# A change to a kernel

A Trainium2 kernel in Tile. Each change is traced through the code before it is run; then its result is given, and at the end why.

## The inputs

From the reference program:

~~~python
D_MODEL = 1024
BATCH = 1
SEQ = 512
DEPTH = 2
EPS = 1e-6
MLA_HEADS = 4
MLA_NOPE = 128
MLA_ROPE = 64
MLA_V = 128
MLA_Q_RANK = 384
MLA_KV_RANK = 256
MLA_ROPE_BASE = 10000.0
Q_BLOCK = 128
GLA_HEADS = 4
GLA_DK = 32
GLA_DV = 64
GLA_GATE_RANK = 16
GLA_GATE_NORM = 16.0
GLA_CHUNK = 64
RET_HEADS = 4
RET_DK = 32
RET_DV = 64
RET_CHUNK = 64
RET_ROPE_BASE = 10000.0
D_MIX = MLA_HEADS * MLA_V + GLA_HEADS * GLA_DV + RET_HEADS * RET_DV
IN_SIZES = (MLA_Q_RANK, MLA_KV_RANK, MLA_ROPE,
            GLA_HEADS * GLA_DK, GLA_HEADS * GLA_DK, GLA_HEADS * GLA_DV, GLA_GATE_RANK, GLA_HEADS * GLA_DV,
            RET_HEADS * RET_DK, RET_HEADS * RET_DK, RET_HEADS * RET_DV, RET_HEADS * RET_DV)
D_IN = sum(IN_SIZES)
D_FF = 2816
CONV_W = 3
DEPTH_2 = 1
HEAD_DIM = 64
BRANCH_WIDTH = D_MODEL // 2
A_GROUPS = ((128, 1), (512, 4), (2048, 16))
A_HEADS = BRANCH_WIDTH // HEAD_DIM
B_HEADS = BRANCH_WIDTH // HEAD_DIM
B_KV_HEADS = B_HEADS // 4
M_HEADS = 4
N_MEM = 256
def setup_inputs(seed=0):
    out = dict(first_inputs(seed))
    for name, value in second_inputs(seed + 1).items():
        if name != "x":
            out[name + "_2"] = value
    return out
def setup_inputs(seed=0):
    import zlib
    import numpy as np
    out = dict(_drawn_inputs(seed))
    spreads = {}
    factors = {'mla_q_norm': 3.836,
     'gla_b_gate': 8.0,
     'gla_out_norm': 7.28,
     'ret_out_norm': 7.267,
     'ffn_norm': 2.8,
     'ffn_conv_b': 3.773,
     'q_norm_2': 8.0,
     'k_norm_2': 8.0,
     'g_mem_2': 4.842}
    for name, (base, spread) in spreads.items():
        noise = np.random.default_rng([zlib.crc32(name.encode()), seed]).standard_normal(out[name].shape)
        drawn = base * np.exp(spread * noise) if base else spread * noise
        out[name] = __import__('jax').numpy.asarray(drawn.astype(out[name].dtype))
    for name, factor in factors.items():
        out[name] = (out[name] * factor).astype(out[name].dtype)
    return out
~~~

## The kernel

This version passes the check below. Parts that the changes do not touch are left out, as marked.

~~~python
import math
from contextlib import ExitStack
import numpy as np
import concourse.bass as bass
import concourse.tile as tile
from concourse import mybir
F32 = mybir.dt.float32
F32R = mybir.dt.float32r
I32 = mybir.dt.int32
AF = mybir.ActivationFunctionType
OP = mybir.AluOpType
AX = mybir.AxisListType.X
PSUM = bass.MemoryType.PSUM
S = 512
D = 1024
EPS = 1e-6
NEG = -1e30
FF = 2816
NP_FF = FF // 128
CHUNKS = ((0, 6), (6, 12), (12, 17), (17, 22))
MASKED = (8, 4, 2, 1, 0)
GBUFS = 43
DBANKS = 3
PACE = dict(
    rank2=11.0,
    rank1=4.0,
    in1=6.0,
    in2=5.0,
    kr2=4.0,
    kr1=9.0,
    gate1=12.5,
    gate2=6.0,
    gla=1.3,
    mix1=1.5,
    mix2=5.0,
    mix3=0.75,
    ret1=2.0,
    ret2=1.0,
    mla=0.9,
    ffn1=5.0,
    ffn2=5.0,
# ... lines 42 to 47 stand in the diff
    com4=1.5,
    com5=1.25,
    op=1.0,
    gqa1=0.88,
    gqa2=1.5,
    cross=2.0,
)
SIZES1 = (384, 256, 64, 128, 128, 256, 16, 256, 128, 128, 256, 256)
OFF1 = [0]
for _s in SIZES1:
    OFF1.append(OFF1[-1] + _s)
(CQ, CKV, KR, GQ, GK, GV, GLR, GG, RQ, RK, RV, RG) = OFF1[:12]
def _span(a, n):
    return list(range(a, a + n))
BQ2 = 4608
MQ2 = BQ2 + 768
GA2 = MQ2 + 512
MG2 = GA2 + 1536
PAIRED = [64 * h + d for i in range(4) for h in (i, i + 4) for d in range(64)]
ROPE64 = _span(0, 16) + _span(32, 16) + _span(16, 16) + _span(48, 16)
SWAP32 = _span(16, 16) + _span(0, 16)
def weight_groups():
    g = []
    for l in range(2):
        k8 = _span(0, D)
        def win(tag, cols):
            g.append(((l, tag), "w_in", l, k8, cols))
# ... lines 75 to 98 left out
        for c, (a, b) in enumerate(CHUNKS):
# ... lines 100 to 113 left out
    def two(tag, name, rows, cols):
        n = len(cols) // 256
        for i in range(n):
            g.append(((2, tag, i), name, 0, rows, cols[256 * i:256 * i + 256]))
    two("km", "w_mem_kv_2", k8, _span(0, 512))
    two("vm", "w_mem_kv_2", k8, _span(512, 512))
    for gi in range(3):
        for j, n in enumerate("qkv"):
            order = ROPE64 if n != "v" else range(64)
            two(f"a{n}{gi}", "w_in_2", k8, [1536 * j + 512 * gi + 64 * h + d for h in range(8) for d in order])
# ... lines 124 to 140 left out
def sub_groups():
    for key, name, l, rows, cols in weight_groups():
        kt = len(rows) // 128
        n = -(-kt * len(cols) // WMAX)
        step = -(-kt // n)
        for k in range(0, kt, step):
            yield key, k, name, l, rows[128 * k:128 * min(k + step, kt)], cols
def group_table():
    table, order, off = {}, [], 0
    for key, k, name, l, rows, cols in sub_groups():
        kt = len(rows) // 128
        assert kt * len(cols) <= WMAX
        order.append((off, k, kt, len(cols)))
        table.setdefault(key, []).append(len(order) - 1)
        off += 128 * kt * len(cols)
    return table, order
def pack_weights(inputs):
    parts = []
    for key, k, name, l, rows, cols in sub_groups():
        w = inputs[name][l][rows][:, cols]
        kt = len(rows) // 128
        parts.append(np.ascontiguousarray(w.reshape(kt, 128, len(cols)).transpose(1, 0, 2)).reshape(-1))
# ... lines 163 to 166 left out
def pack_vecs(inputs):
    cols, where, n = [], {}, 0
    def add(key, v):
        nonlocal n
        t = v.shape[0] // 128
        cols.append(v.reshape(t, 128).T)
# ... lines 173 to 175 left out
        for name, _ in vec_specs():
# ... lines 177 to 183 left out
    return np.ascontiguousarray(np.concatenate(cols, axis=1)), where
def shape_constants():
    f = np.float32
    cols, where, n = [], {}, 0
    def add(key, a):
        nonlocal n
        a = np.ascontiguousarray(np.asarray(a, dtype=f).reshape(128, -1))
        cols.append(a)
# ... lines 192 to 231 left out
    am0 = [np.abs(128 * t + q - (w + k)) <= 64 for t, w in ((0, 0), (1, 64), (3, 256))]
    add("am0", np.where(np.stack(am0, axis=1), 0.0, NEG))
    add("am1", np.where(np.abs(p[:, None] - p[None, :]) <= 64, 0.0, NEG))
    add("am2", np.where(p[:, None] // 32 == p[None, :] // 32, 0.0, NEG))
# ... lines 236 to 239 left out
    add("bc", c.reshape(4, 128, 64).transpose(1, 0, 2))
    add("bs", sn.reshape(4, 128, 64).transpose(1, 0, 2))
    add("sel", (p[:, None] % 32 < 16) & (p[:, None] % 8 == np.arange(512)[None, :] // 64))
    where["block1"] = n1
    return np.concatenate(cols, axis=1), where
class TileList:
    def __init__(self, tiles, per=0):
        self.tiles, self.per = tiles, per
# ... lines 248 to 289 left out
class Prog:
    def __init__(self, tc, ctx, aps, vec_at, cst_at, stop=None):
# ... lines 292 to 295 left out
        pool = lambda name, bufs, **k: ctx.enter_context(tc.tile_pool(name=name, bufs=bufs, **k))
# ... lines 297 to 306 left out
        self.T4 = [slice(t * 128, t * 128 + 128) for t in range(4)]
# ... lines 308 to 317 left out
        nc.scalar.activation(wr, warm, AF.Exp)
        ps = self.bank("warm")
        for _ in range(7):
# ... lines 321 to 326 left out
        self.ident = self.const(self.spool, "ident")
    def const(self, pool, key):
        a, n = self.cst_at[key]
        t = pool.tile([128, n], F32, name="c_" + key)
        self.nc.sync.dma_start(t, self.aps["cst"][:, a:a + n])
        return t
    def vec(self, key, i=0, n=1):
        a, _ = self.vec_at[key]
        return self.vecs[:, a + i:a + i + n]
    def gt(self, name, shape=(128, S), dtype=F32):
        return self.gp.tile(list(shape), dtype, name=name, tag="g", bufs=GBUFS)
# ... lines 338 to 342 left out
    def bank(self, name, shape=(128, S)):
        return self.psd.tile(list(shape), F32, name=name, tag="d", bufs=DBANKS)
    def mbank(self, name, shape=(128, S)):
        return self.psd.tile(list(shape), F32, name=name, tag="m", bufs=8 - DBANKS)
    def load(self, last):
        nc = self.nc
        while self.li <= min(last, len(self.order) - 1):
            off, k, kt, mc = self.order[self.li]
            n = kt * mc
            st = self.wst.tile([128, n], F32, name="wst", tag="wst")
            src = self.aps["w"]
            nc.sync.dma_start(st, bass.AP(tensor=src.tensor, offset=src.offset + off, ap=[[n, 128], [1, n]]))
            self.staged[self.li] = st
            self.li += 1
    def split_weight(self, i):
# ... lines 358 to 369 left out
        nc.scalar.activation(hi, s3, AF.Copy)
# ... lines 371 to 391 left out
        ps = [self.bank("ps") for _ in ws]
# ... lines 393 to 404 left out
        per = 512 // mc
        nb = -(-len(toks) // per)
        ps = [self.bank("pt", (128, per, mc)) for _ in range(nb)]
# ... lines 408 to 418 left out
        for _ in gen:
# ... lines 420 to 433 left out
        for _ in range(3):
# ... lines 435 to 447 left out
        ps = self.mbank("tsq", (128, 4, 128))
# ... lines 449 to 455 left out
        ps = self.mbank("rows", (128, 4, 128))
# ... lines 457 to 485 left out
    def sumsq(self, tiles, gain=None):
# ... lines 487 to 497 left out
    def layer(self, l):
        nc, T4, f, fill = self.nc, self.T4, self.f, self.fill
# ... lines 500 to 510 left out
        self.R, self.Rt = self.rstd(acc, D, "R", wait=PACE["in2"])
# ... lines 512 to 514 left out
        bc = [TileList([self.gt(n, dtype=F32R) for _ in range(4)]) for n in ("bch", "bcl")]
# ... lines 516 to 527 left out
        ps, pg = {}, {}
# ... lines 529 to 575 left out
        nc.scalar.activation(e, z, AF.Tanh, scale=0.5)
# ... lines 577 to 666 left out
    def rope64(self, out, ps, CR, SR, n=128, view=None):
# ... lines 668 to 675 left out
    def gla(self, l, bc):
        nc, c, z, T4, f = self.nc, self.c, self.z, self.T4, self.f
# ... lines 678 to 685 left out
        nc.scalar.activation(ea, ea, AF.Exp, scale=-1.0)
# ... lines 687 to 707 left out
        def factors(li, hs):
# ... lines 709 to 714 left out
            nc.vector.tensor_sub(v(d), v(b), v(b)[:, :, 1:2, 0:1].to_broadcast([128, nb, 2, hs]))
            nc.scalar.activation(v(d)[:, :, 0], v(d)[:, :, 0], AF.Exp, scale=-1.0)
            nc.scalar.activation(v(d)[:, :, 1], v(d)[:, :, 1], AF.Exp)
# ... lines 718 to 723 left out
        nc.scalar.activation(eb, b, AF.Exp)
        kd = self.gt("kd")
        b3 = b.rearrange("p (t i) -> p t i", t=4)
        nc.vector.tensor_sub(kd.rearrange("p (t i) -> p t i", t=4), b3[:, :, 127:].to_broadcast([128, 4, 128]), b3)
        nc.scalar.activation(kd, kd, AF.Exp)
# ... lines 729 to 731 left out
        f(PACE["gate2"])
        states = None
        for li, hs in enumerate(seq):
# ... lines 735 to 737 left out
            if li == 1:
                kps = self.mbank("kps")
# ... lines 740 to 742 left out
                nc.scalar.activation(kdt[:, :384], kps[:, :384], AF.Copy)
# ... lines 744 to 746 left out
            ps = [self.mbank("lv", (128, 4, 64)) for h in range(4)]
# ... lines 748 to 750 left out
            for t in range(4):
                for j0 in range(0, 128, step):
                    c0 = (j0 + off) % 64
                    a = t * 128 + j0
                    for h in range(4):
                        hp = slice(32 * h, 32 * h + 32)
                        nc.tensor.matmul(ps[h][j0:j0 + w, t, c0:c0 + w], ke[hp, a:a + w], qe[hp, a + off:a + off + w],
                                         start=True, stop=True, tile_position=(32 * h, j0))
            f(4 * PACE["gla"])
            for h in range(4):
                if hs == 64:
                    nc.scalar.activation(A[h][:64, :, 64:], ps[h][:64], AF.Copy)
                elif hs >= 16:
                    for j0 in range(0, 128, step):
                        r, cs = slice(j0, j0 + hs), slice(j0 % 64 + hs, j0 % 64 + 2 * hs)
                        nc.scalar.activation(D[h][r, :, cs], ps[h][r, :, cs], AF.Copy)
                else:
                    mi = MASKED.index(hs)
                    mk = c["gmask"][:, mi * 64:mi * 64 + 64].bitcast(I32)
                    nc.vector.copy_predicated(D[h], mk[:, None, :].to_broadcast([128, 4, 64]), ps[h])
            if hs == 0:
                for h in range(4):
                    for r in (slice(0, 64), slice(64, 128)):
                        nc.scalar.activation(A[h][r, :, r], D[h][r], AF.Copy)
        self.mix_out(l, "gg", "gla_out_norm", A, z["gv"], states, qg, bc, 0)
    def states(self, kdt, v, dec):
        nc, c = self.nc, self.c
        st = [None] + [self.gt("st", (128, 256)) for _ in range(3)]
        u = self.mbank("U", (128, 3, 64))
        for t in range(3):
            nc.gpsimd.memset(st[t + 1], 0.0)
            for h in range(4):
                hp = slice(32 * h, 32 * h + 32)
                nc.tensor.matmul(u[hp, t], kdt(t)[:, hp], v[t][:, 64 * h:64 * h + 64], start=True, stop=True)
        for t in range(3):
            for h in range(4):
                hp, cs = slice(32 * h, 32 * h + 32), slice(64 * h, 64 * h + 64)
                if t == 0:
                    nc.vector.tensor_copy(st[1][hp, cs], u[hp, 0])
                else:
                    nc.vector.scalar_tensor_tensor(st[t + 1][hp, cs], st[t][hp, cs], dec(t)[hp], u[hp, t],
                                                   op0=OP.mult, op1=OP.add)
        return st
    def mix_out(self, l, gkey, nkey, A, v, st, qg, bc, b0):
# ... lines 795 to 797 left out
        for tp in range(2):
            o = self.mbank("o", (128, 2, 256))
            first = True
            for j in range(2):
                t = 2 * tp + j
                if t:
                    nc.tensor.matmul(o[:, j], qg[:, t * 128:t * 128 + 128], st[t], start=first, stop=True,
                                     skip_group_check=True)
                    first = False
            for j in range(2):
                t = 2 * tp + j
                for h in range(4):
                    hd = slice(64 * h, 64 * h + 64)
                    for r in (slice(0, 64), slice(64, 128)):
# ... lines 812 to 815 left out
            nc.vector.tensor_reduce(v2[:, 8 * tp:8 * tp + 8], sq.rearrange("p (g d) -> p g d", g=8), AX, OP.add)
            os.append(o)
            f(PACE["mix1"])
        nc.vector.tensor_scalar(v2, v2, 1.0 / 64, EPS, op0=OP.mult, op1=OP.add)
# ... lines 820 to 822 left out
        for tp in range(2):
            y = self.gt("oy", (128, 2, 256))
            g8 = lambda x: x.rearrange("p t (h d) -> p (t h) d", h=4)
            nc.vector.tensor_mul(g8(y), g8(os[tp]), r[:, 8 * tp:8 * tp + 8, None].to_broadcast([128, 8, 64]))
            nc.vector.scalar_tensor_tensor(y, self.z[gkey][tp], 0.5, y, op0=OP.mult, op1=OP.mult)
            ys.append(y)
        f(PACE["mix2"])
        for pr in range(2):
            ps = self.mbank("oT", (128, 4, 128))
            for t in range(4):
                nc.tensor.transpose(ps[:, t, :], ys[t // 2][:, t % 2, 128 * pr:128 * pr + 128], self.ident)
            self.split(bc[0].tiles[b0 + pr], bc[1].tiles[b0 + pr], ps.rearrange("p t i -> p (t i)"),
                       self.vec((l, nkey), pr))
            f(PACE["mix3"])
    def ret(self, l, bc, late, more):
        nc, c, z, T4, f = self.nc, self.c, self.z, self.T4, self.f
# ... lines 839 to 841 left out
        for t in range(3):
            nc.vector.tensor_mul(kd[:, T4[t]].rearrange("p (h d) -> p h d", h=4),
                                 rqk[t][:, 128:].rearrange("p (h d) -> p h d", h=4),
                                 c["rkd"][:, :, None].to_broadcast([128, 4, 32]))
        qk = []
        for i in range(2):
            ps = self.mbank("rT")
# ... lines 849 to 851 left out
            nc.scalar.activation(t, ps, AF.Copy)
# ... lines 853 to 855 left out
        f(PACE["ret1"])
        st = self.states(lambda t: kd[:, T4[t]], z["rv"], lambda t: c["rdec"])
        qd = self.gt("qd")
        nc.vector.tensor_mul(qd.rearrange("p (t i) -> p t i", t=4), rq.rearrange("p (t i) -> p t i", t=4),
                             c["rqd"][:, None, :].to_broadcast([128, 4, 128]))
        A = []
        rd = c["rd"].rearrange("p (h i) -> p h i", h=4)
        ps = [self.mbank("rsc", (128, 4, 128)) for _ in range(4)]
        for t in range(4):
            for h in range(4):
                hp = slice(32 * h, 32 * h + 32)
                nc.tensor.matmul(ps[h][:, t, :], rk[hp, T4[t]], rq[hp, T4[t]], start=True, stop=True)
        for h in range(4):
            a = self.gt("rA", (128, 4, 128))
            nc.vector.tensor_mul(a, ps[h], rd[:, h:h + 1, :].to_broadcast([128, 4, 128]))
            A.append(a)
        f(4 * PACE["ret2"])
# ... lines 873 to 875 left out
        self.mix_out(l, "rg", "ret_out_norm", A, z["rv"], st, qd, bc, 2)
# ... lines 877 to 883 left out
    def mla(self, l, ya):
        nc, c, z, T4, f = self.nc, self.c, self.z, self.T4, self.f
# ... lines 886 to 890 left out
        scale = (128 + 64) ** -0.5
        P, PT, O, ST = {}, {}, {}, {}
        def score(i, u):
            qt, h = u
            nk = 128 * (qt + 1)
            if h == 0:
                ST[qt] = [self.small("sm", (4,)) for _ in range(4)]
            mx, ng, l1, _ = ST[qt]
            s = self.mbank("s")
# ... lines 900 to 905 left out
            nc.vector.tensor_tensor_reduce(p[:, :nk], s[:, :nk], c["causal"][:, 512 - nk:], 1.0, -3e38,
                                           OP.add, OP.max, mx[:, h:h + 1])
            nc.vector.tensor_scalar(ng[:, h:h + 1], mx[:, h:h + 1], -scale, None, op0=OP.mult)
            nc.scalar.activation(p[:, :nk], p[:, :nk], AF.Exp, bias=ng[:, h:h + 1], scale=scale,
                                 accum_out=l1[:, h:h + 1])
        def turn(i, u):
            qt, h = u
            nk = 128 * (qt + 1)
            pp = self.mbank("pp")
            for kt in range(qt + 1):
                nc.tensor.transpose(pp[:, T4[kt]], P[u][:, T4[kt]], self.ident)
            PT[u] = self.gt("pt")
            nc.scalar.activation(PT[u][:, :nk], pp[:, :nk], AF.Copy)
        def value(i, u):
            qt, h = u
            if h == 0:
                O[qt] = self.mbank("o", (128, 4, 128))
            for kt in range(qt + 1):
                nc.tensor.matmul(O[qt][:, h, :], PT[u][:, T4[kt]], v[kt][:, T4[h]], start=kt == 0, stop=kt == qt)
        def close(i, u):
# ... lines 926 to 932 left out
            nc.vector.tensor_mul(on, O[qt], rl[:, :, None].to_broadcast([128, 4, 128]))
# ... lines 934 to 936 left out
            nc.vector.tensor_scalar(ss, ss, 1.0 / 128, EPS, op0=OP.mult, op1=OP.add)
            tt = self.rsqrt(ss, "mr", (4,))
            nc.vector.tensor_mul(on, on, tt[:, :, None].to_broadcast([128, 4, 128]))
# ... lines 940 to 944 left out
        def turn_out(qt):
            yt = self.mbank("yt", (128, 4, 128))
# ... lines 947 to 950 left out
        self.skew(units, ((0, score), (2, turn), (3, value), (3, close), (6, put)), PACE["mla"])
# ... lines 952 to 958 left out
    def ffn(self, l):
# ... lines 960 to 965 left out
        for ci, (a, b) in enumerate(CHUNKS):
            fh = [self.gt("fh", dtype=F32R) for _ in range(b - a)]
            fl = [self.gt("fl", dtype=F32R) for _ in range(b - a)]
            for m in range(a, b):
                g = self.up_pair(l, m, R_at, fh[m - a], fl[m - a])
                if m == 0:
                    self.fill.add("up", g)
                    self.fill.credit = 0.0
                    self.f(PACE["ffn1"])
                    R_at["R"], _ = self.rstd(acc, D, "R", wait=PACE["ffn2"])
# ... lines 976 to 988 left out
    def up_pair(self, l, m, R_at, fh, fl):
        nc = self.nc
        ps = {}
# ... lines 992 to 995 left out
        ap = self.cst1.tile([128, S + 2], F32, name="apad", tag="apad", bufs=2)
# ... lines 997 to 999 left out
        nc.vector.tensor_scalar(cv, ap[:, 2:], self.vec((l, "ffn_conv_w2"), m), self.vec((l, "ffn_conv_b"), m),
                                op0=OP.mult, op1=OP.add)
        nc.vector.scalar_tensor_tensor(cv, ap[:, 1:S + 1], self.vec((l, "ffn_conv_w1"), m), cv,
                                       op0=OP.mult, op1=OP.add)
        nc.vector.scalar_tensor_tensor(cv, ap[:, 0:S], self.vec((l, "ffn_conv_w0"), m), cv,
                                       op0=OP.mult, op1=OP.add)
        nc.scalar.activation(cv, cv, AF.Silu)
        nc.vector.tensor_mul(cv, cv, R)
        nc.vector.tensor_mul(cv, cv, ps[1])
        self.split(fh, fl, cv)
    def run(self):
        nc, tc = self.nc, self.tc
        with tc.tile_pool(name="c1", bufs=1) as c1:
            self.cst1 = c1
            self.c = {k: self.const(c1, k) for k in self.cst_at["block1"] if k not in ("ident", "c64", "s64")}
            for l in range(2):
                self.layer(l)
                if self.stop == (l, "mix"):
                    break
                self.ffn(l)
                if self.stop == (l, "ffn"):
                    break
        if self.stop:
            nc.sync.dma_start(self.aps["out"].rearrange("t (k p) -> p k t", p=128), self.x)
            return
        with tc.tile_pool(name="c2", bufs=1) as c2:
            self.cst1 = c2
# ... lines 1027 to 1033 stand in the diff
        nc.vector.tensor_scalar(self.hb, self.vec("b_merge_2", 0, 24), 0.5, None, op0=OP.mult)
        self.z = {}
        self.norm2()
        for gi in range(3):
            fill.add(f"a{gi}", self.window_dense(gi))
        fill.add("b", self.gqa_dense())
        fill.add("ga", self.gate2("ga"))
        fill.add("mq", self.cross_dense())
        fill.add("gb", self.gate2("gb"))
        og, st = [], []
        self.stats = self.cst1.tile([128, 3, 4, 16], F32, name="stats")
# ... lines 1045 to 1051 stand in the diff
        fill.need("ga")
        opa = self.operand("ga", oa)
        merged = [self.gp.tile([128, 4, S], F32, name="mg", tag="g4", bufs=2) for _ in range(2)]
        self.merged = [merged[m // 4][:, m % 4] for m in range(8)]
        for i in range(4):
            fill.add(("br", 0, i), self.branch(0, i, opa))
        fill.add("gm", self.gate2("gm"))
        ob = self.gqa()
        fill.need("gb")
        opb = self.operand("gb", ob)
        for i in range(4):
            fill.add(("br", 1, i), self.branch(1, i, opb))
        fill.need("mq")
        om = self.cross()
        fill.need("gm")
        opm = self.operand("gm", om)
        for i in range(4):
            fill.add(("br", 2, i), self.branch(2, i, opm))
            if i == 1:
                fill.add("res", self.residual())
        fill.need()
        self.finish()
    def memory(self):
        nc = self.nc
        mt = [self.gt("mt", (128, 2, 256)) for _ in range(4)]
# ... lines 1077 to 1079 left out
        mh, ml = (self.gp.tile([128, 8, 256], F32R, name=n, tag="g4", bufs=2) for n in ("mh", "ml"))
        for k in range(8):
            self.split(mh[:, k], ml[:, k], mk[k], self.vec("g_mem_2", k))
# ... lines 1083 to 1086 left out
        def gen():
            for i in range(2):
                def ev(m, ps):
                    nc.vector.tensor_mul(km[i][:, m], ps[:, :256], R[:, :256])
                yield from self.dense((2, "km", i), mh, ml, 8, ev, n=256)
            for i in range(2):
                def ev(t, ps):
                    nc.scalar.activation(self.vm[t][:, 256 * i:256 * i + 256], ps, AF.Copy, scale=Rt[:, t:t + 1])
                yield from self.dense_tok((2, "vm", i), mh, ml, 8, ev, self.T4[:2])
        self.fill.add("mem", gen())
    def norm2(self):
# ... lines 1098 to 1104 left out
        f(PACE["pre1"])
        s1 = self.tok_sums(self.sumsq(xs), 1)
        f(PACE["pre2"])
        s2 = self.tok_sums(self.sumsq(xs, lambda k: self.vec("final_norm", k)), 1)
        nc.vector.tensor_scalar(s1, s1, 1.0 / D, EPS, op0=OP.mult, op1=OP.add)
# ... lines 1110 to 1112 left out
        nc.vector.tensor_scalar(s2, s2, 1.0 / D, EPS, op0=OP.mult, op1=OP.add)
# ... lines 1114 to 1116 left out
        self.Rt = self.cst1.tile([128, 4], F32, name="Rt2")
        nc.vector.tensor_copy(self.Rt, r2.rearrange("p t g -> p (t g)"))
        self.R = self.cst1.tile([128, S], F32, name="R2")
        nc.scalar.activation(self.R, self.rows(r2), AF.Copy)
# ... lines 1121 to 1124 left out
        nc.scalar.activation(R1, self.rows(r1), AF.Copy)
        for k in range(8):
            nc.vector.scalar_tensor_tensor(xs[k], xs[k], self.vec("final_norm", k), R1, op0=OP.mult, op1=OP.mult)
    def window_dense(self, gi):
        nc, T4, z = self.nc, self.T4, self.z
        r = (1, 4, 16)[gi]
# ... lines 1131 to 1133 left out
        for n, dst in (("q", q), ("k", k)):
            for i in range(2):
                def ev(m, ps):
                    self.rope64(dst[2 * i + m], ps, self.CR, self.SR, view=(flat, perm) if gi else None)
                yield from self.dense((2, f"a{n}{gi}", i), self.xh, self.xl, 8, ev)
        v = [self.gt("av") for _ in range(4)]
        vo = []
        if gi == 0:
            for i in range(2):
                def ev(t, ps):
                    nc.scalar.activation(v[t][:, 256 * i:256 * i + 256], ps, AF.Copy, scale=self.Rt[:, t:t + 1])
                yield from self.dense_tok((2, f"av{gi}", i), self.xh, self.xl, 8, ev, T4)
# ... lines 1146 to 1149 left out
        else:
            def turned(pr, vt):
                def go():
                    pv = self.mbank("pv")
                    for t in range(4):
                        nc.tensor.transpose(pv[:, T4[t]], vt[:, T4[t]], self.ident)
                    nc.scalar.activation(v[pr], pv, AF.Copy)
                return go
            for i in range(2):
# ... lines 1159 to 1162 left out
                yield from self.dense((2, f"av{gi}", i), self.xh, self.xl, 8, ev)
        z[f"a{gi}"] = q, k, v, vo
    def window(self, gi):
        nc, c, T4 = self.nc, self.c, self.T4
        scale = 64 ** -0.5
        q, k, v, vo = self.z[f"a{gi}"]
        if gi < 2:
            og = self.gp.tile([128, 4, S], F32, name="og", tag="g4", bufs=2)
            og = [og[:, i] for i in range(4)]
        else:
            og = [self.gt("og") for _ in range(4)]
        st = self.stats[:, 0] if gi == 0 else self.cst1.tile([128, 4, 16], F32, name="stat", tag="stat", bufs=2)
        mx, sm = st[:, :, :8], st[:, :, 8:]
        PP, PT, O = {}, {}, {}
        half = (slice(0, 64), slice(64, 128))
        if gi == 0:
            wins = [(0, (v[0], v[1])), (64, (vo[0], vo[1])), (192, (vo[1], vo[2])), (256, (v[2], v[3]))]
            am = c["am0"].rearrange("p (t k) -> p t k", t=3)
            units = [(pr, t2) for pr in range(4) for t2 in range(2)]
        else:
            units = [(pr, 0) for pr in range(4)]
        def score(i, u):
            pr, t2 = u
            ng = self.small("ang", (2, 4))
            ps = [self.mbank("as") for _ in range(2)]
            pp = PP[u] = [self.gt("ap") for _ in range(2)]
            if gi == 0:
                win = lambda x: x.rearrange("p (j k) -> p j k", j=2)
                for j in range(2):
                    t = 2 * t2 + j
                    for s, hp in enumerate(half):
                        w0 = wins[t][0]
                        nc.tensor.matmul(win(ps[s])[:, j, :], q[pr][hp, T4[t]], k[pr][hp, w0:w0 + 256],
                                         start=True, stop=True)
                for s in range(2):
                    h = 2 * pr + s
                    for j in range(2):
                        t = 2 * t2 + j
                        nc.vector.tensor_tensor_reduce(win(pp[s])[:, j, :], win(ps[s])[:, j, :],
                                                       am[:, (0, 1, 1, 2)[t], :], 1.0, -3e38,
                                                       OP.add, OP.max, mx[:, t, h:h + 1])
                    nc.vector.tensor_scalar(ng[:, s, :2], mx[:, 2 * t2:2 * t2 + 2, h], -scale, None, op0=OP.mult)
                    for j in range(2):
                        t = 2 * t2 + j
                        nc.scalar.activation(win(pp[s])[:, j, :], win(pp[s])[:, j, :], AF.Exp,
                                             bias=ng[:, s, j:j + 1], scale=scale, accum_out=sm[:, t, h:h + 1])
            else:
                four = lambda x: x.rearrange("p (t k) -> p t k", t=4)
                for t in range(4):
                    for s, hp in enumerate(half):
                        nc.tensor.matmul(ps[s][:, T4[t]], q[pr][hp, T4[t]], k[pr][hp, T4[t]], start=True, stop=True)
                for s in range(2):
                    h = 2 * pr + s
                    nc.vector.tensor_add(four(pp[s]), four(ps[s]),
                                         c[f"am{gi}"][:, None, :].to_broadcast([128, 4, 128]))
                    nc.vector.reduce_max(mx[:, :, h], four(pp[s]), axis=AX)
                    nc.vector.tensor_scalar(ng[:, s], mx[:, :, h], -scale, None, op0=OP.mult)
                    for t in range(4):
                        nc.scalar.activation(pp[s][:, T4[t]], pp[s][:, T4[t]], AF.Exp, bias=ng[:, s, t:t + 1],
                                             scale=scale, accum_out=sm[:, t, h:h + 1])
        def turn(i, u):
            PT[u] = []
            for s in range(2):
                pq = self.mbank("aq")
                for j in range(4):
                    nc.tensor.transpose(pq[:, T4[j]], PP[u][s][:, T4[j]], self.ident)
                pt = self.gt("apt")
                nc.scalar.activation(pt, pq, AF.Copy)
                PT[u].append(pt)
        def value(i, u):
            pr, t2 = u
            if t2 == 0:
                O[pr] = self.mbank("ao")
            o = O[pr]
            if gi == 0:
                for j in range(2):
                    t = 2 * t2 + j
                    for kt in range(2):
                        for s, hp in enumerate(half):
                            h = 2 * pr + s
                            nc.tensor.matmul(o[hp, T4[t]], wins[t][1][kt][:, 64 * h:64 * h + 64],
                                             PT[u][s][:, T4[2 * j + kt]], start=kt == 0, stop=kt == 1)
            else:
                for t in range(4):
                    for s, hp in enumerate(half):
                        a = 128 * t + 64 * s
                        nc.tensor.matmul(o[hp, T4[t]], v[pr][:, a:a + 64], PT[u][s][:, T4[t]], start=True, stop=True)
            if gi or t2 == 1:
# ... lines 1251 to 1256 stand in the diff
        return x if gi == 0 else x.rearrange("p (r i) -> p r i", r=4 if gi == 1 else 16)
    def combine(self, og, st):
        nc, T4, f = self.nc, self.T4, self.f
        scale = 64 ** -0.5
        for gi in (1, 2):
            ps = self.mbank("ct", (16, 512))
            for t in range(4):
                nc.tensor.transpose(ps[:, T4[t]], st[gi][:, t, :], self.ident)
            r = self.gt("crow")[:16]
            nc.scalar.activation(self.natural(r, gi), self.tiled(ps, gi), AF.Copy)
            f(PACE["com1"])
            pb = self.mbank("cb", (128, 4, 16))
            for t in range(4):
                nc.tensor.transpose(pb[:, t, :], r[:, T4[t]], self.ident[:16, :16])
            nc.scalar.activation(self.stats[:, gi], pb, AF.Copy)
            f(PACE["com1"])
        M, L = self.stats[:, :, :, :8], self.stats[:, :, :, 8:]
        F = self.gt("cF", (128, 4, 4, 32))
        nc.gpsimd.memset(F, 0.0)
        E, W = (self.gt(n, (128, 4, 4, 8))[:, :3] for n in ("cE", "cW"))
        mx = self.small("cmx", (4, 8))
        nc.vector.tensor_max(mx, M[:, 0], M[:, 1])
        nc.vector.tensor_max(mx, mx, M[:, 2])
        nc.vector.tensor_sub(E, M, mx[:, None].to_broadcast([128, 3, 4, 8]))
        nc.scalar.activation(E, E, AF.Exp, scale=scale)
        f(PACE["com2"])
# ... lines 1283 to 1287 left out
        nc.vector.tensor_mul(E, E, den[:, None].to_broadcast([128, 3, 4, 8]))
# ... lines 1289 to 1294 left out
        f(PACE["com3"])
        ps = self.mbank("cf", (128, 4, 128))
# ... lines 1297 to 1299 left out
        nc.scalar.activation(fr, ps.rearrange("p t i -> p (t i)"), AF.Copy)
        f(PACE["com4"])
        for pr in range(4):
            for gi in range(3):
                ps = self.mbank("cw")
                r = slice(32 * gi, 32 * gi + 16)
                nc.tensor.matmul(ps, self.sel[r, T4[pr]], fr[r], start=True, stop=True)
                nc.vector.tensor_mul(og[gi][pr], og[gi][pr], ps)
                f(PACE["com5"])
            nc.gpsimd.tensor_add(og[0][pr], og[0][pr], og[1][pr])
            nc.gpsimd.tensor_add(og[0][pr], og[0][pr], og[2][pr])
        return og[0]
# ... lines 1312 to 1320 left out
    def operand(self, key, o):
        nc = self.nc
        res = [], []
        for i in range(4):
# ... lines 1325 to 1330 left out
            self.f(PACE["op"])
        return TileList(res[0]), TileList(res[1])
    def branch(self, j, i, op):
        nc = self.nc
        gates = []
        def ev(m, ps):
# ... lines 1337 to 1339 left out
            nc.scalar.activation(z, z, AF.Tanh, scale=0.5, bias=self.hb[:, n:n + 1])
            gates.append(z)
        yield from self.dense((2, "mg", j, i), self.xh, self.xl, 8, ev)
        def ev(m, ps):
            t = self.merged[2 * i + m]
            z = gates[m]
            nc.vector.scalar_tensor_tensor(t if j == 0 else z, z, 1.0, ps, op0=OP.add, op1=OP.mult)
# ... lines 1347 to 1349 left out
    def gqa_dense(self):
        nc, c, T4 = self.nc, self.c, self.T4
# ... lines 1352 to 1355 left out
        for j in range(2):
            tc_, ts_ = (self.cst1.tile([128, 4, 64], F32, name=f"bt{j}{n}") for n in "cs")
            for t, key, g in ((tc_, "bc", 2 * j), (ts_, "bs", 2 * j + 1)):
                nc.vector.tensor_mul(t, c[key].rearrange("p (t d) -> p t d", t=4),
                                     gn[:, g:g + 1].to_broadcast([128, 4, 64]))
            tabs.append((tc_, ts_))
        def normed(z, tab, out, t0, nt, nh):
# ... lines 1363 to 1365 left out
            nc.vector.tensor_reduce(ss, sq.rearrange("p (g d) -> p g d", g=8), AX, OP.add)
            nc.vector.tensor_scalar(ss, ss, 1.0 / 64, EPS, op0=OP.mult, op1=OP.add)
            r = self.rsqrt(ss, "br", (8,))
            def turn():
                z8 = z.rearrange("p t (h d) -> p (t h) d", d=64)
                nc.vector.tensor_mul(z8, z8, r[:, :, None].to_broadcast([128, 8, 64]))
                ts = slice(t0, t0 + nt)
                four = lambda x: x.rearrange("p t (h d) -> p t h d", h=nh)
                nc.gpsimd.tensor_mul(four(out), four(z), tab[0][:, ts, None, :].to_broadcast([128, nt, nh, 64]))
                q4 = sq.rearrange("p (t h d) -> p t h d", t=nt, h=nh)
                for a in range(0, 64, 32):
                    for x in range(a, a + 32, 16):
                        y = 2 * a + 16 - x
                        nc.vector.tensor_mul(q4[:, :, :, x:x + 16], four(z)[:, :, :, y:y + 16],
                                             tab[1][:, ts, None, x:x + 16].to_broadcast([128, nt, nh, 16]))
# ... lines 1381 to 1383 left out
        for i in range(2):
            z = [self.gt("bz", (128, 2, 256)) for _ in range(2)]
            def ev(t, ps):
                nc.scalar.activation(z[t // 2][:, t % 2], ps, AF.Copy, scale=self.Rt[:, t:t + 1])
# ... lines 1388 to 1393 left out
        def ev(t, ps):
            nc.scalar.activation(zk[:, t], ps[:, :128], AF.Copy, scale=self.Rt[:, t:t + 1])
            nc.scalar.activation(v[:, t], ps[:, 128:], AF.Copy, scale=self.Rt[:, t:t + 1])
# ... lines 1397 to 1400 left out
        def doubled():
            for s in range(2):
                nc.gpsimd.tensor_copy(kd[s], k[:, :, None, 64 * s:64 * s + 64].to_broadcast([128, 4, 2, 64]))
        def keys():
            for s in range(2):
                pk = self.mbank("bkp")
# ... lines 1407 to 1411 left out
        def queries(u):
            qT[u] = [self.gt("bqT", dtype=F32R) for _ in range(2)]
            pb = self.mbank("bqp")
# ... lines 1415 to 1421 left out
    def gqa(self):
        nc, T4, f = self.nc, self.T4, self.f
# ... lines 1424 to 1426 left out
        scale = 64 ** -0.5
        res = []
        ST, P, PT = {}, {}, {}
        def score(i, u):
            pr, s, t = u
            if t == 0:
                ST[pr, s] = self.small("bmx", (4,)), self.small("bl", (4,))
            mx, l = ST[pr, s]
            ps = self.mbank("bs")
            nc.tensor.matmul(ps, qT[pr][s][:, T4[t]], kh[s], start=True, stop=False)
            nc.tensor.matmul(ps, qT[pr][s][:, T4[t]], kl[s], start=False, stop=True)
            nc.vector.reduce_max(mx[:, t:t + 1], ps, axis=AX)
            nc.vector.tensor_scalar(mx[:, t:t + 1], mx[:, t:t + 1], -scale, None, op0=OP.mult)
            p = P[u] = self.gt("bp")
            nc.scalar.activation(p, ps, AF.Exp, bias=mx[:, t:t + 1], scale=scale, accum_out=l[:, t:t + 1])
            nc.vector.reciprocal(l[:, t:t + 1], l[:, t:t + 1])
            nc.vector.tensor_scalar(p, p, l[:, t:t + 1], None, op0=OP.mult)
        def turn(i, u):
            pr, s, kt = u
            pq = self.mbank("bpq")
            for t in range(4):
                nc.tensor.transpose(pq[:, T4[t]], P[pr, s, t][:, T4[kt]], self.ident)
            PT[u] = self.gt("bpt")
            nc.scalar.activation(PT[u], pq, AF.Copy)
        def value(i, u):
            pr, s, kt = u
            if (s, kt) != (1, 3):
                return
            o = self.mbank("bo")
            for j in range(4):
                for w in range(2):
                    hp = slice(64 * w, 64 * w + 64)
                    nc.tensor.matmul(o[hp], v[:, j, hp], PT[pr, w, j], start=j == 0, stop=j == 3)
            ob = self.gt("ob")
            nc.scalar.activation(ob, o, AF.Copy)
# ... lines 1462 to 1465 left out
        units = [(pr, s, t) for pr in range(4) for s in range(2) for t in range(4)]
        self.skew(units, ((0, ahead), (0, score), (5, turn), (6, value)), PACE["gqa2"])
# ... lines 1468 to 1477 left out
    def cross(self):
        nc, T4 = self.nc, self.T4
# ... lines 1480 to 1486 left out
        scale = 128 ** -0.5
        res = []
        P, PT, O = {}, {}, {}
        def score(i, u):
            h, t2 = u
            ps = self.mbank("ms", (128, 2, 256))
# ... lines 1493 to 1495 left out
            mx, l = self.small("mmx", (2,)), self.small("mml", (2,))
            nc.vector.reduce_max(mx, ps, axis=AX)
            nc.vector.tensor_scalar(mx, mx, -scale, None, op0=OP.mult)
            p = P[u] = self.gt("mp", (128, 2, 256))
            for j in range(2):
                nc.scalar.activation(p[:, j, :], ps[:, j, :], AF.Exp, bias=mx[:, j:j + 1], scale=scale,
                                     accum_out=l[:, j:j + 1])
            nc.vector.reciprocal(l, l)
            nc.vector.tensor_mul(p, p, l[:, :, None].to_broadcast([128, 2, 256]))
        def turn(i, u):
            h, kt = u
            pq = self.mbank("mpq")
# ... lines 1508 to 1511 left out
        def value(i, u):
            h, kt = u
            if kt == 0:
                O[h] = self.mbank("mo")
            vh, vl = (x[:, T4[h]] for x in vm[kt])
            self.mm3(O[h], vh, vl, *PT[u], kt == 0, kt == 1)
            if kt == 1:
                om = self.gt("om")
                nc.scalar.activation(om, O[h], AF.Copy)
                res.append(om)
        units = [(h, t2) for h in range(4) for t2 in range(2)]
        self.skew(units, ((0, score), (3, turn), (4, value)), PACE["cross"])
        return res
    def residual(self):
        nc = self.nc
        self.xt = self.x.rearrange("p (a b) s -> p a (b s)", b=2).rearrange("p a (t c) -> p a t c", t=4)
        for kp in range(4):
            ps = [self.mbank("xT", (128, 2, 2, 128)) for _ in range(2)]
# ... lines 1530 to 1532 left out
            for j in range(2):
                nc.scalar.activation(self.xt[:, kp, 2 * j:2 * j + 2], ps[j].rearrange("p t b c -> p t (b c)"), AF.Copy)
            yield 0.9
    def finish(self):
        nc, T4 = self.nc, self.T4
# ... lines 1538 to 1552 left out
        ps = [self.bank("ps") for _ in range(3)] + [self.mbank("po")]
# ... lines 1554 to 1561 left out
        for t in range(4):
            ps = self.mbank("po")
# ... lines 1564 to 1569 left out
            nc.vector.tensor_reduce(v, ss[:, t], AX, OP.add)
            nc.vector.tensor_scalar(v, v, 1.0 / D, EPS, op0=OP.mult, op1=OP.add)
            r = self.rsqrt(v, "ort", (1,))
            for c in (1, 0):
                o = y[t, c].rearrange("p (a b) -> p a b", a=2)
                nc.vector.scalar_tensor_tensor(o, o, r, self.xt[:, 2 * c:2 * c + 2, t], op0=OP.mult, op1=OP.add)
# ... lines 1576 to 1608 left out
~~~

## The check

Each version is built for the chip and then run in the instruction-level simulator with its race detector on. The run must end, and the outputs must be finite and agree with the reference within bounds. A version can fail by a data race, a semaphore race, a deadlock, NaN or inf, wrong values, a read of memory that it has not written, or a refusal by the build. The simulator fills memory that was never written with NaN and refuses most reads of bytes that still belong to an earlier tile. Tile gives a tile its slot at its first write; tiles of one tag take their slots in the order in which the code first writes them, while other ready work may be reordered; a deadlock over slots is found when the kernel is built. The race detector takes semaphore waits and drains, with what follows from them, as order. Queue order serves between TensorE's matmuls and transposes, except in the row-tile case below; on another engine it does not order a compute instruction's write after an earlier compute instruction's read, whatever the distance. It also counts as data races, when nothing orders them, two engines on one PSUM bank and 32-partition quadrant, reads included; two matmuls from different row tiles of one tiling mode into one bank and quadrant; and two Pool instructions in which different Q7 cores both read or both write the same 16 partitions, the cores being counted from each operand's start partition. A wait on an engine's compute instruction covers its earlier compute instructions. Most reads of SBUF or PSUM bytes last written under another tensor's name are refused, padding included.

## Change 1, to the kernel above

~~~diff
--- before.py
+++ after.py
@@ -42,6 +42,8 @@
     pre1=6.0,
     pre2=7.5,
     win=4.76,
+    blk1=2.5,
+    blk2=3.0,
     com1=1.0,
     com2=1.5,
     com3=3.0,
@@ -1027,7 +1029,7 @@
             self.block2()
     def block2(self):
         nc, fill = self.nc, self.fill
-        self.c = {k: self.const(self.cst1, k) for k in ("am0", "am1", "am2", "bc", "bs")}
+        self.c = {k: self.const(self.cst1, k) for k in ("am0", "am1", "bc", "bs")}
         self.sel = self.cst1.tile([128, 512], F32R, name="selr")
         nc.scalar.activation(self.sel, self.gtab("sel"), AF.Copy)
         self.hb = self.cst1.tile([128, 24], F32, name="hb")
@@ -1045,7 +1047,7 @@
         for gi in range(3):
             fill.need(f"a{gi}")
             fill.settle()
-            o, ml = self.window(gi)
+            o, ml = self.window(gi) if gi < 2 else self.window_blocks()
             og.append(o)
             st.append(ml)
         oa = self.combine(og, st)
@@ -1251,6 +1253,49 @@
                 nc.scalar.activation(self.natural(og[pr], gi), self.tiled(o, gi), AF.Copy)
         self.skew(units, ((0, score), (2, turn), (3, value)), PACE["win"])
         return og, st
+    def window_blocks(self):
+        nc, T4, f = self.nc, self.T4, self.f
+        scale = 64 ** -0.5
+        q, k, v, _ = self.z["a2"]
+        st = self.cst1.tile([128, 4, 16], F32, name="stat", tag="stat", bufs=2)
+        og = [self.gt("og") for _ in range(4)]
+        half = (slice(0, 64), slice(64, 128))
+        ps = [self.mbank("as", (128, 4, 4, 32)) for _ in range(2)]
+        for pr in range(4):
+            for t in range(4):
+                for b in range(4):
+                    cols = slice(128 * t + 32 * b, 128 * t + 32 * b + 32)
+                    for s, hp in enumerate(half):
+                        nc.tensor.matmul(ps[s][32 * b:32 * b + 32, pr, t], q[pr][hp, cols], k[pr][hp, cols],
+                                         start=True, stop=True, tile_position=(64 * s, 32 * b))
+            f(PACE["blk1"])
+        pt = []
+        for s in range(2):
+            mx, sm = (st[:, :, 8 * w + s:8 * w + s + 7:2].rearrange("p t r -> p r t") for w in range(2))
+            nc.vector.tensor_reduce(mx, ps[s], AX, OP.max)
+            p = self.gt("ap", (128, 4, 4, 32))
+            nc.vector.tensor_sub(p, ps[s], mx[:, :, :, None].to_broadcast([128, 4, 4, 32]))
+            nc.scalar.activation(p, p, AF.Exp, scale=scale)
+            nc.vector.tensor_reduce(sm, p, AX, OP.add)
+            t = self.gt("apt", (128, 4, 4, 32))
+            nc.vector.transpose(t.rearrange("p r t k -> p (r t k)"), p.rearrange("p r t k -> p (r t k)"))
+            pt.append(t)
+            f(PACE["blk2"])
+        f(PACE["blk2"])
+        o = [self.mbank("ao") for _ in range(4)]
+        for t in range(4):
+            for j in range(4):
+                for b in range(4):
+                    pr = (b + j) % 4
+                    r, cols = slice(32 * b, 32 * b + 32), slice(128 * t + 32 * b, 128 * t + 32 * b + 32)
+                    for s, hp in enumerate(half):
+                        a = 128 * t + 64 * s
+                        nc.tensor.matmul(o[pr][hp, cols], v[pr][r, a:a + 64], pt[s][r, pr, t], start=True, stop=True,
+                                         tile_position=(32 * b, 64 * s))
+            f(PACE["blk1"])
+        for pr in range(4):
+            nc.scalar.activation(self.natural(og[pr], 2), self.tiled(o[pr], 2), AF.Copy)
+        return og, st
     def natural(self, x, gi):
         return x if gi == 0 else x.rearrange("p (i r) -> p r i", r=4 if gi == 1 else 16)
     def tiled(self, x, gi):
~~~

### Trace

1. The diff, hunk by hunk.
- Hunk 1 adds the pacing constants `blk1` and `blk2` to `PACE`; no buffer is touched.
- Hunk 2 drops the load of the constant `am2` from `self.c` in `block2`.
- Hunk 3 sends `gi == 2` to `window_blocks()` in place of `window(2)`.
- Hunk 4 adds `window_blocks`: tag `stat` (one tile), tag `g` (`og` ×4, `ap` ×2, `apt` ×2), PSUM tag `m` (`ps` ×2, `o` ×4), tiled score matmuls, a softmax on VectorE with its exponential on ScalarE, a VectorE transpose, tiled value matmuls, four ScalarE copies.

2. Is `am2` still read? The printed read is `c[f"am{gi}"]` in `window`, which now runs for `gi` 0 and 1 only. `shape_constants` still adds `am2`, so every offset in `cst_at` stays as it was. No printed line asks for the missing key.

3. Shapes and slots. `mbank("as", (128, 4, 4, 32))` holds 4·4·32 = 512 fp32, 2048 bytes, one bank. Tag `m` has `8 - DBANKS` = 5 slots. `ps[0]` and `ps[1]` take two. The order of first writes to `o` is set by `t=0, j=0`: `b=0..3` gives `pr = 0,1,2,3`. So `o[0..2]` can take the other three slots, and `o[3]` needs one more. `ps[0]` is released after its `tensor_reduce` and `tensor_sub`, neither of which waits on `o`. The value matmuls need `pt`, which lies behind those reads anyway. Do fills hold an `m` slot across this? `turned` and `keys` take a bank and evacuate it in the same routine as far as printed; the `Fill` class is left out. The printed lines show no slot cycle. The `stat` tile is the second of its tag, two of `bufs=2`, as in `window(2)`. Tag `g` peaks at eight new tiles, against four `og` plus skewed `ap` and `apt` pairs before.

4. Score matmuls. `ps[s][32 * b:32 * b + 32, pr, t]` with `q[pr][hp, cols]` and `k[pr][hp, cols]`: K = 64, M = 32, N = 32. For `t=0, b=0, s=0`: operands start at partition 0, output at 0, position (0, 0). For `t=2, b=1, s=1`: columns 288..319, operands at 64, output at 32, position (64, 32). For `t=3, b=3, s=1`: columns 480..511, position (64, 96). Each position matches the start partitions, which is the rule in the Trainium skill's page TensorE: Matmul & The Clock Gate. Row tile 0 writes only `ps[0]` and row tile 64 only `ps[1]`, so two row tiles never meet in one bank. Each matmul has `start=True, stop=True`; clearing the bits leaves earlier data in place, and nothing accumulates. The loops over `pr`, `t`, `b` cover all 128 × 512 elements of both tiles.

5. Does the block form equal the masked form? `am2` is 0 where `p // 32` agrees for query and key, and `NEG` elsewhere. The old code kept only the diagonal 32×32 blocks of each 128-token tile, and these are exactly the blocks now computed.

6. Statistics. `st[:, :, 8 * w + s:8 * w + s + 7:2]`: `w=0, s=0` gives 0,2,4,6; `w=0, s=1` gives 1,3,5,7; `w=1, s=1` gives `9:16:2` = 9,11,13,15, stop 16 in range. Column `2*pr + s` is the old `h`. After the rearrange `mx` is [p, r, t], matching `ps[s]` as [p, pr, t, k] reduced over k. All 16 columns for 4 tiles are written before `combine` transposes `st[gi][:, t, :]`. The max is of raw scores and the sum is of exp(scale·(score − max)), as before; the row maximum gives 1, so the sum is at least 1 and finite. `tensor_sub` takes one PSUM input and one SBUF input, which is legal. Both `ps[s]` readers are on VectorE, so no two engines read one bank.

7. The transpose. `p` viewed as [128, 512] fp32, SBUF to SBUF, both dims multiples of 32. The Trainium skill's page VectorE: DVE Perf Modes states that this transpose turns 32×32 blocks independently. Block (quadrant b, columns of `pr, t`) holds [query, key] and becomes [key, query] on the same partitions, which is what `pt[s][r, pr, t]` must be as moving operand. The name `t` is reused for the tile, appended to `pt`, and rebound by the next `for t`; nothing reads the old binding afterwards.

8. Value matmul values. `v[pr]` holds tokens on partitions and, per tile `t`, 128 channels, as read by the old `v[pr][:, a:a + 64]`. Slicing `r` takes the 32 keys of block `b`. K = 32, M = 64, N = 32; operands start at `32*b`, output at `64*s`, position `(32 * b, 64 * s)`. For fixed `t` and `b`, `j=0..3` visits every `pr`, so each `o[pr]` receives all 16 column blocks on both halves. The layout equals the old `o`, so `natural` and `tiled` apply unchanged.

9. Value matmul banks. Which row tiles write `o[0]`, partitions 0..63, at `t=0`?
- `j=0`: `b=0`, row tile 0, columns 0..31, issue number 0.
- `j=1`: `(b+1)%4 = 0` gives `b=3`, row tile 96, columns 96..127, issue number 14.
- `j=2`: `b=2`, row tile 64, issue number 20.
- `j=3`: `b=1`, row tile 32, issue number 26.
For `o[1]`: `j=0, b=1` (row tile 32, number 2), then `j=1, b=0` (row tile 0, number 8). The last trip `t=3` repeats the pattern. The rotation keeps the four row tiles of one `j` in four banks, but across `j` every bank gets all four row tiles, in the same tiling mode and on the same quadrants. The Trainium skill's page PSUM — Partial Sum Buffer says different row tiles may not use one bank at the same time and that software must synchronise them; disjoint columns do not help.

10. What orders numbers 2 and 8 on `o[1]`? The matmuls between them are queue order, which the check does not accept across row tiles. The waits these matmuls carry are on `pt`, `v` and the slots of `o`. Those come from VectorE and ScalarE work or earlier releases, none of which follows from the value matmuls. Tile gives two TensorE instructions queue order only. `f(PACE["blk1"])` stands after the `j` loop, so no fill work is written between the `j` rounds of one `t`. The slot wait at the first write of `o[3]` covers earlier readers of that slot, not matmul 2. In `gla` and `ret` each row tile `h` has its own `ps[h]`; here that separation is lost, and the pair stays unordered.

11. Remaining places. The final copies read `o[pr]` on ScalarE after its writers, by Tile's cross-engine waits. `og` and `st` return in the form `combine` takes. Fill matmuls write their own tiles in other banks.

12. Weighing. Shapes, positions, values and coverage hold up in steps 2 to 8, and no refusal or slot cycle follows from the printed lines. The finding of steps 9 and 10 rests on missing order rather than timing, so it stands on every schedule: row tiles 32 and 0 write one bank and quadrant of `o[1]` at `t=0` with nothing between them. The forecast is a data race on PSUM in the value matmuls.

Verdict before the run: it fails with a data race (chance of passing: 10 in 100).

### Result

The version failed with a data race.

~~~text
PsumBankConflict: PSUM bank conflict (core 0): PE WRITE(ao_13401) and the earlier PE WRITE(ao_13401) both use PSUM bank 5, partitions 0-31, and nothing orders them: the earlier instruction is PE instruction #8015 and engine PE is only synchronized with PE instructions through #8013. PSUM collision: two Tensor Engine matmuls from different row tiles (stationary operands at SBUF partitions 32 and 0, tiling mode 32x64) write the same PSUM bank quadrant (partitions 0-63 and 0-63) without ordering. The PE array runs different row tiles of one tiling mode concurrently; on trn2 this is NRT error 1004 (PSUM_COLLISION) at 4 or more fp32 columns per matmul and silently wrong sums at 1-2 columns.
Prior Instruction I-13406 :  PE Matmult out=[dt.float32@ao_13401_set+32:[[512, 64], [1, 32]]] in=[dt.float32@apt_13245_set+16512:[[512, 32], [1, 32]], dt.float32@av_12856_set+16384:[[512, 32], [1, 64]]] start_tensor_calc=True stop_tensor_calc=True tile_size=(32, 64) tile_position=(32, 0) 
Current Instruction I-13412 :  PE Matmult out=[dt.float32@ao_13401_set:[[512, 64], [1, 32]]] in=[dt.float32@apt_13245_set+128:[[512, 32], [1, 32]], dt.float32@av_12856_set:[[512, 32], [1, 64]]] start_tensor_calc=True stop_tensor_calc=True tile_size=(32, 64) tile_position=(0, 0) 
~~~

## Trying a fix

Steps 9 and 10 found it. I-13406 and I-13412 lie six apart, as issue numbers 2 and 8 do: row tiles 32 and 0 in `o[1]`, here `ao_13401` in bank 5. PE instruction #8015 is the unordered one. Each row tile needs its own bank.

~~~diff
--- before.py
+++ after.py
@@ -1283,17 +1283,18 @@
             f(PACE["blk2"])
         f(PACE["blk2"])
-        o = [self.mbank("ao") for _ in range(4)]
+        o = [self.mbank("ao", (128, 4, 4, 32)) for _ in range(4)]
         for t in range(4):
             for j in range(4):
                 for b in range(4):
                     pr = (b + j) % 4
-                    r, cols = slice(32 * b, 32 * b + 32), slice(128 * t + 32 * b, 128 * t + 32 * b + 32)
+                    r = slice(32 * b, 32 * b + 32)
                     for s, hp in enumerate(half):
                         a = 128 * t + 64 * s
-                        nc.tensor.matmul(o[pr][hp, cols], v[pr][r, a:a + 64], pt[s][r, pr, t], start=True, stop=True,
+                        nc.tensor.matmul(o[b][hp, pr, t], v[pr][r, a:a + 64], pt[s][r, pr, t], start=True, stop=True,
                                          tile_position=(32 * b, 64 * s))
             f(PACE["blk1"])
-        for pr in range(4):
-            nc.scalar.activation(self.natural(og[pr], 2), self.tiled(o[pr], 2), AF.Copy)
+        for b in range(4):
+            for pr in range(4):
+                nc.scalar.activation(self.natural(og[pr], 2)[:, b:b + 13:4], o[b][:, pr], AF.Copy)
         return og, st
     def natural(self, x, gi):
~~~

Now `o[b]` takes only row tile `32 * b`. Its 4·4·32 fp32 fill one bank, so the four `m` slots and their first-write order stay. Block `4 * t + b` of the old layout is row `b:b + 13:4` of the natural view, and each copy moves 4×32 elements on both sides. Sixteen copies cover all of `og`. The strided output view is the new risk, besides any later fault that the first one hid. Chance of passing: 88 in 100.

The patched version passed the check.

The run confirms that a bank per row tile removes the collision and that the strided output view is right; the patched version was not run on a chip. The patch cures the fault: `o[b]` receives row tile `32 * b` alone, with no order added. It keeps the tiled value matmuls but gives up the four whole-bank copies: sixteen smaller ones replace them, and each `og[pr]` is complete only after all four banks are read.

## Why change 1 failed

The deciding rule is the one that step 9 cites: two row tiles of one tiling mode may not write one bank and quadrant at once, and software must order them. With 32 columns per matmul, an overlap on trn2 raises error 1004, so a chip is exposed too (not run). The replaced `window(2)` used `v[pr][:, a:a + 64]`, all 128 partitions, one row tile.

The trace in hindsight. Steps 9 and 10 decided it, and the reported pair is the one they named. Step 3 is false in "Tag `g` peaks at eight new tiles": eight is only the number declared. The `og` writes follow value matmuls that need both `apt`, so both `ap` are finished by then; in the patched version every copy of a bank also follows that bank's last matmul at `t=3`. Step 3's slot argument rested on the left-out `Fill` class; the build finished, so no slot cycle existed. Step 10's claim that no wait covers matmul 2 is confirmed by the message. The patched version keeps the lines of steps 4 to 7 unchanged, and its pass bears them out.

To carry over. Where matmuls whose operands cover only part of the partitions are added, with `tile_position` or without, list for each PSUM tile every row tile that writes it over the whole loop nest, not only within one round. A rotation that parts neighbouring matmuls still brings different row tiles to one bank and quadrant with queue order alone between them. In one tiling mode such a pair needs separate banks or quadrants, or a wait or an explicit drain between the two; a bank per row tile, as in the patch, is one way and not the only one.
